# A change to a kernel

A Trainium2 kernel in raw Bass. Each change is traced through the code before it is run; then its result is given, and at the end why.

## The inputs

From the reference program:

~~~python
D_MODEL = 1024
BATCH = 1
SEQ = 512
DEPTH = 2
N_MIXERS = 2
PLE_DIM = 256
ATT_HEADS = 16
ATT_HEAD_DIM = 64
ATT_WIDTH = ATT_HEADS * ATT_HEAD_DIM
QUERY_BLOCK = 128
REC_HEADS = 8
REC_KEY_DIM = 128
REC_VAL_DIM = 128
REC_WIDTH = REC_HEADS * REC_KEY_DIM
REC_VWIDTH = REC_HEADS * REC_VAL_DIM
CHUNK = 64
N_ATT_LAYERS = (DEPTH + 1) // 2
N_REC_LAYERS = DEPTH // 2
EPS = 1e-6
DEPTH_2 = 1
HEAD_DIM = 64
N_HEADS_A = 8
N_HEADS_B = 8
WIDTH_A = N_HEADS_A * HEAD_DIM
WIDTH_B = N_HEADS_B * HEAD_DIM
ROPE_DIM = HEAD_DIM // 4
ROPE_THETA = 500000.0
IDX_HEADS = 8
IDX_DIM = 64
TOPK_MAX = 256
BLOCK_Q = 128
D_FF = 4 * D_MODEL
IN_SPLITS = (WIDTH_A, WIDTH_A, WIDTH_A,
             WIDTH_B, WIDTH_B, WIDTH_B,
             IDX_HEADS * IDX_DIM, IDX_DIM,
             IDX_HEADS,
             D_MODEL, D_MODEL)
IN_COLS = sum(IN_SPLITS)
_drawn_inputs = setup_inputs
def setup_inputs(seed=0):
    out = dict(first_inputs(seed))
    for name, value in second_inputs(seed + 1).items():
        if name != "x":
            out[name + "_2"] = value
    return out
def setup_inputs(seed=0):
    import zlib
    import numpy as np
    out = dict(_drawn_inputs(seed))
    spreads = {}
    factors = {'b_ada_2': 4.807, 'g_post_mix_2': 3.677, 'g_pre_ffn_2': 3.712, 'g_post_ffn_2': 3.82}
    for name, (base, spread) in spreads.items():
        noise = np.random.default_rng([zlib.crc32(name.encode()), seed]).standard_normal(out[name].shape)
        drawn = base * np.exp(spread * noise) if base else spread * noise
        out[name] = __import__('jax').numpy.asarray(drawn.astype(out[name].dtype))
    for name, factor in factors.items():
        out[name] = (out[name] * factor).astype(out[name].dtype)
    return out
~~~

## The kernel

This version passes the check below. Parts that the changes do not touch are left out, as marked.

~~~python
from contextlib import ExitStack
import numpy as np
import concourse.bass as bass
from concourse import mybir
P = 128
T = 512
TT = T // P
D = 1024
KT = D // P
G = 512
HD = 64
NEG = -3.0e38
# ... lines 13 to 17 left out
STK_DENSE = [(8, 0, 2, 1, 3, 2), (0, 3, 3, 2, 4, 4), (0, 3, 3, 2, 4, 4), (0, 3, 3, 2, 8, 0)]
GATE_A = [3, 7, 0, 4, 1, 5, 2, 6]
GATE_B = [3, 7, 0, 4, 1, 5, 2, 6]
# ... lines 21 to 28 stand in the diff
ALU = mybir.AluOpType
ACT = mybir.ActivationFunctionType
AX = mybir.AxisListType
# ... lines 32 to 38 left out
STAGES = [
    ("tv0", "AAAA", 2, 0, 0), ("v0", "AAAA", 2, 0, 0), ("fl0", "A", 0, 0, 0), ("q0", "A" * 8, 4, 0, 0), ("ka0", "AAAA", 2, 0, 0),
    ("ada_r", "A", 0, 0, 0), ("kb0", "AAAA", 2, 0, 0), ("ada_c", "A", 0, 0, 0), ("g0", "", 4, 0, 0),
# ... lines 42 to 45 left out
    ("b2", "A" * 8, 4, 0, 0), ("ga2", "", 4, 0, 0), ("gb2", "", 4, 0, 0), ("merge2", "A" * 16, 4, 16, 8),
# ... lines 47 to 55 left out
SLOTS = 3
def stk(i, e, u):
# ... lines 58 to 63 stand in the diff
    def mark(self, ins):
        self.n += 1
# ... lines 66 to 68 left out
    def after(self, ins):
        self.mark(ins)
        self.wait()
def build(nc, a):
    ctx = ExitStack()
    with ctx:
        def sb(name, shape, dt=F32):
# ... lines 76 to 83 left out
        feat = {x: slot[x][:, :].rearrange("p (k t) -> p k t", k=KT) for x in "ABCD"}
# ... lines 85 to 90 left out
        wk = nc.alloc_sbuf_tensor_at("work_hi", [P, KT, T], F32, offset=y_at)
# ... lines 92 to 106 left out
        mask = sb("causal_mask", [P, T])
# ... lines 108 to 112 left out
        ident = sb("ident", [P, P])
# ... lines 114 to 123 left out
        sel_neg = sb("head_select_neg", [P, 16], F32R)
# ... lines 125 to 151 left out
        stk_sp = [[feat["A"][:, 3 * e, :], feat["A"][:, 3 * e + 1, :], (wk, wl)[e][:, 6, :]] for e in range(2)]
# ... lines 153 to 158 left out
        r_sc = [wk[:, 4 + e, :] for e in range(2)]
        def gate1(tile):
            return wk[:, 6 + tile, :] if tile < 2 else feat["A"][:, tile - 2, :]
        r_f2 = wk[:, 0:4, :].rearrange("p a (b c) -> p (a b) c", b=2)
        r_tree = wl[:, 0:4, :].rearrange("p a (b c) -> p (a b) c", b=2)
        r_kt = [wl[:, 4 + e, 0:384] for e in range(2)]
        r_st = [[wl[:, 4 + e, 384:512]] + [wl[:, 6, (2 * e + j) * P:(2 * e + j + 1) * P] for j in range(2)] for e in range(2)]
        r_junk = wl[:, 7, 0:2 * P]
# ... lines 167 to 175 stand in the diff
        w_split, w_ready, w_free = sem("w_split"), sem("w_ready"), sem("w_free")
        bank_full, free = sem("bank_full"), {"A": sem("free_act"), "D": sem("free_dve")}
# ... lines 178 to 181 left out
        S = {}
        def sg(name):
            if name not in S:
                S[name] = sem(name)
            return S[name]
        def emptied(n):
            return free[WHO[n]], WHO[:n + 1].count(WHO[n])
# ... lines 189 to 226 left out
        by_tiles("g0")
# ... lines 228 to 240 left out
        by_tiles("ga2")
# ... lines 242 to 260 left out
        def _(sp):
# ... lines 262 to 275 left out
            def load_beside(w, c0):
                for t in range(4):
                    s = slot_of()
                    sp.dma_start(beside_r[s], cols(w, c0 + t * 256, 256, kn=KT)).then_inc(w_landed[s], 16)
# ... lines 280 to 287 left out
            first = [2 * D, 2 * D + G, 0, G, D, D + G]
# ... lines 289 to 343 left out
        def _(pool):
# ... lines 345 to 358 left out
        def _(pe):
            def wait_bank(n):
                if n >= 8:
                    pe.wait_ge(*emptied(n - 8))
# ... lines 363 to 429 left out
            def norm_and_values(name, ready):
                n0, c, _, _ = BASE[name]
                def part(m, ch, k0=0, kn=4):
# ... lines 433 to 437 left out
                for ch in range(2):
                    for m in range(2):
                        if m == 0:
                            pe.wait_ge(w_ready, c + (ch - 1))
                        if ch == 0:
                            pe.wait_ge(*emptied(n0 + TV_T[m] + 1))
                            wait_bank(n0 + TV_V[m])
                        if (ch, m) == (1, 1):
                            part(1, 1, 0, 1)
                            turn(n0 + TV_T[2], 2, tok["D"], (ready, 3))
                            part(1, 1, 1, 3).then_inc(bank_full, 1)
                        elif ch == 1:
                            part(m, ch).then_inc(bank_full, 1)
# ... lines 451 to 453 left out
                for m in range(2, 4):
                    pe.wait_ge(*emptied(n0 + TV_T[m] + 1))
                    wait_bank(n0 + TV_V[m])
                    mm = part(m, 0)
                    if m == 3:
                        mm.then_inc(w_free, 1)
                    part(m, 1).then_inc(bank_full, 1)
            def beside(x, tile, k):
                c = BASE[x][1] + tile // 2
                cut = slice(tile % 2 * P, tile % 2 * P + P)
                if k == 0:
                    pe.wait_ge(sg(x + "_free"), tile + 1)
                    pe.wait_ge(w_ready, c - 1)
                w_h, w_l = beside_h[c % SLOTS][:, k, cut], beside_l[c % SLOTS][:, k, cut]
                pe.matmul(ps[:, 7, :], w_h, xh[:, k, :], start=k == 0, stop=False)
                pe.matmul(ps[:, 7, :], w_h, xl[:, k, :], start=False, stop=False)
                mm = pe.matmul(ps[:, 7, :], w_l, xh[:, k, :], start=False, stop=k == 7)
                if k == 7:
                    mm.then_inc(sg(x + "_full"), 1)
# ... lines 473 to 487 stand in the diff
                            if not bias:
                                mm.then_inc(sg(x + "_scores"), 1)
                        if bias:
                            for e in range(2):
# ... lines 492 to 520 stand in the diff
                pe.wait_ge(sg("v_lo"), k + 1)
                for m in range(TT):
                    mm = three(bank(n0 + m), k // 4, k % 4, xh, xl, k, m, False, k == 0, k == KT - 1)
                    if k == KT - 1:
# ... lines 525 to 527 left out
            def row_of_roots(ch, m):
                if ch == 0 and m == 0:
                    pe.wait_ge(const_in, 16)
                    pe.wait_ge(*emptied(n0))
                    for t in range(TT):
                        mm = pe.matmul(ps[:, 0, t * P:t * P + P], stat[:, 32 + t:33 + t].broadcast_to([P, P]), ident[:, :], start=True, stop=True)
# ... lines 534 to 559 left out
            pe.wait_ge(*emptied(BASE["ada_r"][0]))
            wait_bank(n)
            picks = ident[:, :].rearrange("p (q r) -> p r q", q=4)
            for c in range(4):
                mm = pe.matmul(bank(n)[:, 8 * c:8 * c + 8], ada_rows[:, c * P:c * P + P], picks[:, 0:2, :], start=True, stop=True)
# ... lines 565 to 571 stand in the diff
                       tile_ready=None if l else lambda m: (sg("fox_out"), 8 if m == 3 else 7),
                       between=last_pair_turned if l else None)
                if l == 0:
                    pe.wait_ge(sg("g0_free"), KT + 1)
                n = BASE[f"pt{l}"][0]
                pe.wait_ge(sg("p_in"), 16 * (l + 1))
                for k in range(2):
                    wait_bank(n + k)
                    for t in range(TT):
                        tr = pe.transpose(bank(n + k)[:, t * P:t * P + P], tok_p[:, t, k * P:k * P + P], ident[:, :])
                    tr.then_inc(bank_full, 1)
                if l == 1:
# ... lines 584 to 586 left out
                    pe.transpose(bank(n)[:, 0:P], small[:, 0:P], ident[:, :]).then_inc(bank_full, 1)
                groups(f"outb{l}", 1, False, act_h=yh, act_l=yl)
                n0, c0, _, _ = BASE[f"mid{l}"]
                pe.wait_ge(*emptied(BASE[f"pt{l}"][0] + 1))
# ... lines 591 to 595 left out
                group_by_halves(BASE[f"pg{l}"][0] + 4, BASE[f"pg{l}"][1] + 2, xh, xl, last=gate_bank(l, 7),
                                ahead_of_last=lambda: first_turns(f"tv{l + 1}", sg(f"tv{l + 1}_xn")))
# ... lines 598 to 626 left out
            pe.wait_ge(*emptied(n - 5))
            pe.sem_inc(sg("rec_full"), 2)
            for i in range(4):
                q_, k_ = [feat["A"][:, 2 * i + e, :] for e in range(2)], [feat["C"][:, 2 * i + e, :] for e in range(2)]
                if i < 2:
                    pe.wait_ge(sg("f_ready"), 2 if i == 0 else KT)
                for s in range(8):
                    if (i, s) == (0, 1):
                        pe.wait_ge(*emptied(n - 2))
                        pe.wait_ge(*emptied(n - 1))
                    for e in range(2):
# ... lines 638 to 644 left out
                        for j in range(TT):
                            for b in range(0, P, w if s < 6 else 2 * w):
                                ks, qs = j * P + b, j * P + b + (w if s > 5 else 0)
# ... lines 648 to 687 left out
            def permuted(n, m, matrix, src):
                pe.wait_ge(*emptied(m))
# ... lines 690 to 695 left out
            n, c, _, _ = BASE["qi2"]
# ... lines 697 to 715 left out
            n, c, _, _ = BASE["vb2"]
            for m in range(TT):
# ... lines 718 to 728 left out
                for q in range(1, TT):
                    kw = (q + 1) * P
                    for e in range(2):
                        wait_bank(n + 2 * q + e - 1)
                    for e in range(2):
                        hs = slice(HD * e, HD * e + HD)
                        pe.matmul(bank(n + 2 * q + e - 1)[:, 0:kw], feat["A"][hs, m, q * P:q * P + P], ki_raw[hs, 0:kw],
                                  start=True, stop=True).then_inc(bank_full, 1)
                n += 7
            n0, c0, u0, _ = BASE["qka2"]
            for g in range(2):
                rope_group(n0 + 8 * g, c0 + 2 * g)
            n0, c0, _, _ = BASE["b2"]
# ... lines 742 to 748 stand in the diff
                return ps[:, 3 * e + u, o + (t0 - j) * P:o + (TT - j) * P]
            def stick_scores(i, j, stop):
                qs, ks = feat["D"][:, i, :], feat["D"][:, 4 + i, :]
                for e in range(2):
                    hs = slice(HD * e, HD * e + HD)
                    mm = pe.matmul(unit_bank(e, j, j), ks[hs, j * P:j * P + P], qs[hs, j * P:T], start=True, stop=stop)
# ... lines 755 to 772 left out
            def stick_beside(i, block):
                first = sum(STK_DENSE[i][:block])
                for unit in range(first, first + STK_DENSE[i][block]):
                    beside("gb2", 2 * i + unit // 8, unit % 8)
            def stick_output(i):
                if i > 0:
                    pe.wait_ge(sg("stk_out"), i)
                for j in range(TT):
                    for e in range(2):
                        hs, v0 = slice(HD * e, HD * e + HD), G + i * P + HD * e
# ... lines 783 to 791 left out
            pe.wait_ge(sg("ga2_free"), KT + 1)
# ... lines 793 to 810 left out
            n0, c0, _, _ = BASE["merge2"]
# ... lines 812 to 817 left out
            n0, c, _, _ = BASE["norm3"]
# ... lines 819 to 828 left out
            pe.wait_ge(*emptied(n0 + 3))
# ... lines 830 to 834 left out
            pe.wait_ge(*emptied(n0 + 7))
# ... lines 836 to 842 left out
            n, c, _, _ = BASE["ffn"]
# ... lines 844 to 854 left out
        def _(act):
            A = Chain(act, act_self)
            highs = [0]
            def high(c):
# ... lines 859 to 863 left out
                act.activation(wh[s][:, 0:kn, :], raw[s][:, 0:kn, :], ACT.Copy).then_inc(w_split, 1)
            def high_after(name, d=0):
                high(BASE[name][1] + d + 2)
            def empty(n, dst, func=ACT.Copy, **kw):
                act.wait_ge(bank_full, n + 1)
                act.activation(dst, ps[:, n % 8, :], func, **kw).then_inc(free["A"], 1)
# ... lines 870 to 873 left out
            def square(name, src, total, to=None):
# ... lines 875 to 878 left out
                act.activation(to, src, ACT.Square, scale=1.0 / 32.0, accum_out=total).then_inc(sg(name + "_squared"), 1)
                squares.append((sg(name + "_squared"), 1 + sum(x[0] is sg(name + "_squared") for x in squares)))
            def add_eps(name, x):
                act.wait_ge(*squares[-1])
                act.activation(x, x, ACT.Identity, bias=eps).then_inc(sg(name + "_eps"), 1)
            def root(name, dst, x, bias):
                act.wait_ge(*squares[-1])
                act.activation(dst, x, ACT.Sqrt, bias=bias).then_inc(sg(name + "_root"), 1)
# ... lines 887 to 889 left out
            def turned(name, n, t):
                for b in range(2):
                    act.wait_ge(bank_full, n + b + 1)
                    act.activation(xh[:, 4 * b:4 * b + 4, t * P:t * P + P], ps[:, (n + b) % 8, :].rearrange("p (k c) -> p k c", k=4),
                                   ACT.Copy).then_inc(sg(name + "_hi"), 1)
# ... lines 895 to 915 left out
            def out_and_ple(l):
# ... lines 917 to 929 left out
                for k in range(2):
                    act.wait_ge(bank_full, n + k + 1)
                    act.activation(p_h[:, k, :], ps[:, (n + k) % 8, :], ACT.Copy).then_inc(sg(f"pt{l}_hi"), 1)
                if l == 1:
                    n = BASE["modt"][0]
                    act.wait_ge(bank_full, n + 1)
                    act.activation(mod_rows, ps[0:48, n % 8, 0:P], ACT.Copy).then_inc(free["A"], 1)
                    act.wait_ge(*emptied(n))
# ... lines 938 to 955 left out
                else:
# ... lines 957 to 959 left out
                    act.dma_start(wki, a["c_w_ki"].rearrange("p (k n) -> p k n", k=KT)).then_inc(sg("ki_in"), 16)
                n0, _, u0, _ = BASE[f"pg{l}"]
                name = f"tv{l + 1}"
                def gate(m):
                    empty_to_ev(gate_bank(l, m), u0 + m, ACT.Sigmoid)
# ... lines 965 to 970 left out
                for m in range(8):
                    if m == 4:
                        high_after(f"pg{l}", 2)
                    if m == 7:
                        turned(name, BASE[name][0] + TV_T[0], 0)
                        turned(name, BASE[name][0] + TV_T[1], 1)
                        high_after(f"pg{l}", 3)
                    gate(m)
                    if m == 1:
                        high_after(f"pg{l}", 1)
# ... lines 981 to 988 left out
                square_of_half(7)
                norm_and_values(name, (lambda m: tok["D"][:, m, 0:G]) if l == 0 else (lambda m: tok["C"][:, m, 0:G]))
# ... lines 991 to 1018 stand in the diff
                act.wait_ge(sg("g0_full"), tile + 1)
                act.activation(g, ps[:, 7, :], ACT.Copy, scale=0.5).then_inc(sg("g0_free"), 1)
# ... lines 1021 to 1023 left out
            act.dma_start(ident[:, :], a["c_ident"]).then_inc(const_in, 16)
# ... lines 1025 to 1027 left out
            for k in range(KT):
                act.wait_ge(sg(f"first_in{k // 2}"), 32 if k % 4 < 2 else 16)
                act.activation(xh[:, k, :], x_cols[:, k, :], ACT.Copy, scale=gain0[:, k:k + 1]).then_inc(sg("first_hi"), 1)
                if k % 4 == 2:
                    act.wait_ge(w_landed[k // 4], 16)
                act.activation(wh[k // 4][:, k % 4, :], raw[k // 4][:, k % 4, :], ACT.Copy).then_inc(sg("first_hi"), 1)
            highs[0] = 2
            act.dma_start(wfl, a["c_w_fl"].rearrange("p (k n) -> p k n", k=KT)).then_inc(sg("fl_in"), 16)
            act.dma_start(mask[:, :], a["c_mask"]).then_inc(late_in, 16)
# ... lines 1037 to 1053 left out
            empty(n, feat["B"][:, 6, :], ACT.Identity, bias=bfc)
            act.wait_ge(*emptied(n))
            act.preload_act_table_set("natural_log_exp_and_others")
            A.after(act.activation(feat["B"][:, 7, :], feat["B"][:, 6, :], ACT.Abs))
            A.after(act.activation(feat["B"][:, 7, :], feat["B"][:, 7, :], ACT.Exp, scale=-1.0))
            act.activation(feat["B"][:, 7, :], feat["B"][:, 7, :], ACT.Ln, bias=1.0).then_inc(sg("fl_ln"), 1)
            act.preload_act_table_set("exp_and_others")
            empty_groups("q0", 2, lambda m: feat["A"][:, m, :], scale=HD ** -0.5)
            act.wait_ge(sg("fox_bias"), 1)
            empty_groups("ka0", 1, lambda m: feat["B"][:, m, :])
            high_after("kb0", 0)
# ... lines 1065 to 1067 left out
            act.wait_ge(bank_full, n + 1)
            act.activation(msum.rearrange("p (i c) -> p c i", c=4), ps[:, n % 8, 0:32].rearrange("p (c i) -> p c i", c=4), ACT.Copy)\
# ... lines 1070 to 1076 stand in the diff
            empty_groups("v1", 1, lambda m: tok["D"][:, m, G:D])
            n0, _, u0, _ = BASE["fq1"]
            for m in range(8):
                if m % 4 == 0:
                    high_after("fq1", m // 2)
                empty_to_ev(n0 + m, u0 + m, ACT.Sigmoid)
                if m % 4 == 3:
                    high_after("fq1", m // 2)
            empty_groups("fq1", 1, lambda m: feat["A"][:, m, :], skip=8)
            act.wait_ge(sg("f_ready"), KT)
            act.dma_start(ev[:, 0, 0:192], a["c_levels"]).then_inc(sg("level_in"), 16)
            act.wait_ge(sg("last_sums"), 1)
            act.activation(ada_rows, ps[:, BASE["ada_l"][0] % 8, :], ACT.Copy).then_inc(sg("rows_moved"), 1)
# ... lines 1090 to 1100 left out
            for i in range(4):
# ... lines 1102 to 1110 left out
                for e in range(2):
                    act.wait_ge(sg("kd_turned"), 2 * i + (e + 1))
                    act.activation(r_kt[e], ps[:, 3 + e, 0:384], ACT.Copy).then_inc(sg("kd_copied"), 1)
# ... lines 1114 to 1123 left out
                act.activation(r, r, ACT.Sqrt, bias=eps, scale=1.0 / P).then_inc(sg("o_root"), 1)
# ... lines 1125 to 1145 left out
            n, _, u, _ = BASE["qi2"]
# ... lines 1147 to 1154 left out
            for m in range(TT):
                empty(n + 7 * m, tok["C"][:, m, G:D])
                if m == 1:
                    high_after("vb2", 0)
                for j in range(6):
# ... lines 1160 to 1163 left out
                    kw = (j // 2 + 2) * P
                    act.activation(idx_r[b % 4][:, 0:kw], ps[:, (n + 7 * m + j + 1) % 8, 0:kw], ACT.Relu).then_inc(free["A"], 1)
            high_after("vb2", 1)
            act.wait_ge(sg("idx_acc"), 24)
            rope_group("qka2", 0, lambda m: feat["B"][:, m, :], HD ** -0.5)
            rope_group("qka2", 1, lambda m: feat["B"][:, 4 + m, :], 1.0)
            empty_groups("b2", 1, lambda m: feat["D"][:, m, :], scale=HD ** -0.5)
            act.wait_ge(ev_free, BASE["qka2"][2] + 12)
            empty_groups("b2", 1, lambda m: feat["D"][:, 4 + m, :], skip=4)
# ... lines 1173 to 1179 stand in the diff
            def stick_logs(i, u):
                w = STK_COLS[u]
# ... lines 1182 to 1184 left out
                for e in range(2):
                    act.wait_ge(sg("stk_abs"), stk(i, e, u))
                    act.activation(stk_sp[e][u][:, 0:w], stk_sp[e][u][:, 0:w], ACT.Exp, scale=-1.0).then_inc(sg("stk_exp"), 1)
                for e in range(2):
                    act.wait_ge(sg("stk_exp"), stk(i, e, u))
                    act.activation(stk_sp[e][u][:, 0:w], stk_sp[e][u][:, 0:w], ACT.Ln, bias=1.0).then_inc(sg("stk_ln"), 1)
            def stick_weights(i, u):
                w = STK_COLS[u]
                for e in range(2):
                    act.wait_ge(sg("stk_arg"), stk(i, e, u))
                    act.activation(stk_at[e][u][:, 0:w], ps[:, 3 * e + u, 0:w], ACT.Exp).then_inc(sg("stk_att"), 1)
# ... lines 1196 to 1214 left out
            n0, _, u0, _ = BASE["merge2"]
# ... lines 1216 to 1260 left out
            n, c, u, _ = BASE["norm3"]
# ... lines 1262 to 1265 left out
            n, c, u, _ = BASE["ffn"]
# ... lines 1267 to 1277 left out
            for m in range(8):
                half, t = divmod(m, 4)
                act.wait_ge(*emptied(n + m))
# ... lines 1281 to 1288 left out
        def _(dve):
# ... lines 1290 to 1319 left out
                V.mark(dve.tensor_tensor(tok["D"][:, t, cut], h[:, t, cut], g[:, cut], ALU.mult))
# ... lines 1321 to 1333 left out
                    dve.tensor_tensor(tok["B"][:, m, 0:G], ps[:, (n + m) % 8, :], grow[:, 0:G], ALU.mult).then_inc(free["D"], 1)
            def gain_of_second_half(l, m):
                n = BASE[f"outb{l}"][0] + m
                dve.wait_ge(sg(f"outb{l}_squared"), m + 1)
                V.mark(dve.tensor_tensor(tok["B"][:, m, G:D], ps[:, n % 8, :], grow[:, G:D], ALU.mult))
                dve.wait_ge(sg(f"outb{l}_root"), m + 1)
                V.wait()
                dve.reciprocal(stat[:, 12 + m:13 + m], stat[:, 12 + m:13 + m]).then_inc(free["D"], 1)
            def new_rows(l, m):
                dve.wait_ge(*emptied(BASE[f"outb{l}"][0] + m))
                dve.scalar_tensor_tensor(out=h[:, m, :], in0=tok["B"][:, m, :], scalar=stat[:, 12 + m:13 + m], in1=h[:, m, :],
                                         op0=ALU.mult, op1=ALU.add).then_inc(sg(f"post{l}"), 1)
# ... lines 1346 to 1348 left out
            def out_and_ple(l):
# ... lines 1350 to 1353 left out
                    dve.tensor_tensor(p_l[:, k, :], ps[:, (n + k) % 8, :], p_h[:, k, :].bitcast(F32), ALU.subtract).then_inc(free["D"], 1)
# ... lines 1355 to 1358 left out
                n0, _, u0, _ = BASE[f"pg{l}"]
                name = f"tv{l + 1}"
                g, s_ = g_row, s_row if l else None
                def add_gated(m):
                    half, t = divmod(m, 4)
                    dve.wait_ge(*emptied(gate_bank(l, m)))
                    e = ev[:, (u0 + m) % 4, :]
                    hh = h[:, t, half * G:half * G + G]
                    V.after(dve.tensor_tensor(e, e, tok["A"][:, t, half * G:half * G + G], ALU.mult))
# ... lines 1368 to 1405 left out
                roots(2)
                unit_rows(name, 2, g, s_)
# ... lines 1408 to 1447 stand in the diff
                g, w = feat["A"][:, i, :], feat["B"][:, i, :]
                dve.wait_ge(sg("g0_tanh"), i + 1)
                V.after(dve.scalar_tensor_tensor(out=g, in0=w, scalar=1.0, in1=g, op0=ALU.add, op1=ALU.mult))
            def split_of_fox(i):
                w = feat["B"][:, i, :]
# ... lines 1453 to 1459 stand in the diff
                for n in range(first, last):
                    acc = ada_acc[n]
                    for c in (2 * n, 2 * n + 1):
                        dve.wait_ge(sg(f"ada_landed{c % 3}"), 16 * (c // 3 + 1))
                        for k in range(4):
# ... lines 1465 to 1468 left out
                            else:
                                V.after(dve.scalar_tensor_tensor(out=acc, in0=w, scalar=s, in1=acc, op0=ALU.mult, op1=ALU.add))
# ... lines 1471 to 1474 left out
            def modulation_columns(first, last, sums):
# ... lines 1476 to 1502 left out
            for m in range(TT):
                dve.wait_ge(sg("tv0_root"), m + 1)
                dve.reciprocal(stat[:, 32 + m:33 + m], stat[:, 32 + m:33 + m]).then_inc(sg("tv0_inv"), 1)
# ... lines 1506 to 1525 left out
            V.after(dve.tensor_copy(lbc[:, 0:2, :], lb_in))
            V.after(dve.tensor_tensor(lbc[:, 2, :], lbc[:, 0, :], lbc[:, 1, :], ALU.max))
            dve.tensor_tensor(lbc[:, 3, :], lbc[:, 0, :], lbc[:, 2, :], ALU.subtract)
# ... lines 1529 to 1535 stand in the diff
            V.after(dve.tensor_tensor(lbc[:, 0, :], lbc[:, 3, :], lbc[:, 4, :], ALU.add))
            V.after(dve.reciprocal(lbc[:, 1, :], lbc[:, 0, :]))
            V.after(dve.tensor_tensor(lbc[:, 3, :], lbc[:, 3, :], lbc[:, 1, :], ALU.mult))
            V.after(dve.tensor_tensor(lbc[:, 4, :], lbc[:, 4, :], lbc[:, 1, :], ALU.mult))
            V.after(dve.tensor_tensor(lbc[:, 1, :], lbc[:, 3, :], lbc[:, 4, :], ALU.add))
            V.after(dve.tensor_tensor(lbc[:, 1, :], lbc[:, 1, :], lbc[:, 3, :], ALU.subtract))
            V.after(dve.tensor_scalar(lbc[:, 0, :], lbc[:, 1, :], -1.0, 1.0, ALU.mult, ALU.add))
            V.after(dve.tensor_scalar(lbc[:, 5, :], lbc[:, 0, :], -1.0, None, ALU.mult))
            modulation(8, 12)
            dve.wait_ge(*emptied(BASE["ada_c"][0]))
            modulation_columns(0, 32, msum)
            n0, _, u0, _ = BASE["fq1"]
            for m in range(8):
                dve.wait_ge(*emptied(n0 + m))
                e = ev[:, (u0 + m) % 4, :]
                V.mark(dve.tensor_scalar(feat["B"][:, m, :], e, lbc[:, 0, m:m + 1], lbc[:, 1, m:m + 1], ALU.mult, ALU.add))
# ... lines 1552 to 1566 left out
            dve.sem_inc(free["D"], 1)
# ... lines 1568 to 1570 left out
            def invert(i):
                dve.wait_ge(sg("o_root"), i + 1)
                dve.reciprocal(stat2[:, 8 * i:8 * i + 8], stat2[:, 8 * i:8 * i + 8]).then_inc(sg("o_inverse"), 1)
# ... lines 1574 to 1577 left out
                dve.scalar_tensor_tensor(out=feat["B"][:, k, :], in0=ps[:, b, :], scalar=ocol[:, 0:1], in1=gate1(k),
                                         op0=ALU.mult, op1=ALU.mult).then_inc(sg("o_gated"), 1)
            def split_output(k):
                dve.wait_ge(sg("o_gated"), k + 1)
                V.after(dve.tensor_copy(yh[:, k, :], feat["B"][:, k, :]))
                dve.tensor_tensor(yl[:, k, :], feat["B"][:, k, :], yh[:, k, :].bitcast(F32), ALU.subtract).then_inc(sg("rec_split"), 1)
# ... lines 1584 to 1588 left out
                        dve.tensor_tensor(q_[e], q_[e], feat["B"][:, 2 * i + e, :], ALU.mult).then_inc(sg("lev_qk"), 1)
# ... lines 1590 to 1638 left out
            def rope_tile(n, u, dst):
                dve.wait_ge(*emptied(n))
# ... lines 1641 to 1646 left out
            n, _, u, _ = BASE["qi2"]
            ki_sin, turned = feat["A"][:, 4, :], ps[:, (n + 9) % 8, :].rearrange("p (t c) -> p t c", t=TT)
# ... lines 1649 to 1652 left out
            dve.sem_inc(free["D"], 3)
            V.after(dve.tensor_tensor(ki_raw, ki_raw, ki_sin, ALU.add))
            dve.sem_inc(sg("ki_ready"), 1)
            def index_sums(m):
                for j in range(6):
                    b, q, hh = 6 * m + j, j // 2 + 1, 2 * m + j % 2
                    kw = (q + 1) * P
                    strip = isc[:, KOFF[q]:KOFF[q] + kw]
                    dve.wait_ge(*emptied(BASE["vb2"][0] + 7 * m + j + 1))
# ... lines 1662 to 1667 left out
                rope_tile(n + b, u + m, feat["A"][:, m, :])
# ... lines 1669 to 1672 left out
            def choose(q):
                kw = (q + 1) * P
                strip, w, e = isc[:, KOFF[q]:KOFF[q] + kw], tw[:, 0:kw], eq[:, 0:kw]
# ... lines 1676 to 1683 left out
            def compare(q):
                kw = (q + 1) * P
                strip, w, e = isc[:, KOFF[q]:KOFF[q] + kw], tw[:, 0:kw], eq[:, 0:kw]
                V.after(dve.tensor_scalar(e, strip, m8[:, 7:8], None, ALU.is_equal))
                V.after(dve.tensor_scalar(w, strip, m8[:, 7:8], None, ALU.is_gt))
                V.after(dve.tensor_reduce(stat[:, 24:25], w, AX.X, ALU.add))
                V.after(dve.tensor_scalar(stat[:, 25:26], stat[:, 24:25], -1.0, float(TOPK), ALU.mult, ALU.add))
            def keep_ties(q):
                kw = (q + 1) * P
                strip, w, e = isc[:, KOFF[q]:KOFF[q] + kw], tw[:, 0:kw], eq[:, 0:kw]
                V.after(dve.tensor_tensor_scan(strip, e, e, 0.0, ALU.add, ALU.bypass))
                V.after(dve.scalar_tensor_tensor(out=e, in0=strip, scalar=stat[:, 25:26], in1=e, op0=ALU.is_le, op1=ALU.mult))
                V.after(dve.tensor_tensor(w, w, e, ALU.add))
                V.after(dve.tensor_scalar(strip, w, 1.0, -NEG, ALU.subtract, ALU.mult))
            V.after(dve.tensor_copy(isc[:, 0:P], mask[:, 384:512]))
            choose(1)
            n, _, u, _ = BASE["qka2"]
            for m in range(4):
                rope_tile(n + 4 + m, u + m, feat["B"][:, m, :])
            choose(2)
            for m in range(4):
# ... lines 1705 to 1716 stand in the diff
            attention("top", 4, lambda q: isc[:, KOFF[q]:KOFF[q] + (q + 1) * P], top_s, output_of_top, last_strip)
            dve.sem_inc(sg("gb2_free"), 1)
            def diagonals(x, u):
                return x[:, 0:384].rearrange("p (a c) -> p a c", c=P)[:, 0:3:2, :] if u == 2 else x[:, 0:P].unsqueeze(1)
            def each(mask_, u):
                return mask_.unsqueeze(1).broadcast_to([P, 2 if u == 2 else 1, P])
            def stick_masks(i, u):
                for e in range(2):
                    dve.wait_ge(sg("stk_r"), stk(i, e, u))
                    x = diagonals(ps[:, 3 * e + u, :], u)
                    dve.tensor_tensor(x, x, each(strict_neg, u), ALU.add).then_inc(sg("stk_arg"), 1)
# ... lines 1728 to 1738 left out
                dve.tensor_copy(ev[:, second, :] if i == 0 else feat["D"][:, i - 1 + 4 * second, :], ps[:, 7, :]).then_inc(sg("gb2_free"), 1)
# ... lines 1740 to 1757 left out
                        dve.tensor_copy(feat["D"][:, 3 + 4 * j, :], ev[:, j, :]).then_inc(sg("gb2_moved"), 1)
# ... lines 1759 to 1763 left out
            n0, _, u0, s0 = BASE["merge2"]
            for g in range(4):
                for m in range(4):
                    k = 4 * (g // 2) + m
                    dve.wait_ge(*emptied(n0 + 4 * g + m))
                    dve.wait_ge(sg("gates"), KT + k + 1 if g % 2 else m + 1 if g == 0 else KT + 4)
# ... lines 1770 to 1773 left out
                        V.after(dve.tensor_tensor(e, e, feat["D"][:, GATE_B[k], :], ALU.mult))
# ... lines 1775 to 1795 left out
            def squared_relu(n, u, s, i):
                for m in range(4):
                    dve.wait_ge(*emptied(n + m))
# ... lines 1799 to 1802 left out
            n, _, u, s = BASE["ffn"]
            for i in range(1, 9):
# ... lines 1805 to 1807 left out
                if i > 0:
                    for m in range(8 if i < 8 else 4):
# ... lines 1810 to 1812 left out
                            dve.tensor_copy(y, ps[:, (n + m) % 8, :]).then_inc(free["D"], 1)
                        else:
                            dve.wait_ge(*emptied(n + m - (12 if i < 8 else 8)))
                            dve.tensor_tensor(y, y, ps[:, (n + m) % 8, :], ALU.add).then_inc(free["D"], 1)
# ... lines 1817 to 1819 left out
            for t in range(TT):
                dve.wait_ge(*emptied(n + t))
                V.after(dve.tensor_tensor(tok["D"][:, t, 0:G], tok["B"][:, t, 0:G], grow[:, 0:G], ALU.mult))
            for t in range(TT):
# ... lines 1824 to 1826 left out
                dve.tensor_tensor(y, y, ps[:, (n + m) % 8, :], ALU.add).then_inc(free["D"], 1)
                dve.wait_ge(*emptied(n + m))
                V.mark(dve.tensor_tensor(tok["D"][:, t, G:D], y, grow[:, G:D], ALU.mult))
                dve.wait_ge(sg("post3_root"), t + 1)
                V.after(dve.reciprocal(stat[:, 12 + t:13 + t], stat[:, 12 + t:13 + t]))
                dve.scalar_tensor_tensor(out=h[:, t, :], in0=tok["D"][:, t, :], scalar=stat[:, 12 + t:13 + t], in1=h[:, t, :],
                                         op0=ALU.mult, op1=ALU.add).then_inc(sg("final"), 1)
# ... lines 1834 to 1893 left out
~~~

## The check

Each version is built for the chip and then run in the instruction-level simulator with its race detector on. The run must end, and the outputs must be finite and agree with the reference within bounds. A version can fail by a data race, a semaphore race, a deadlock, NaN or inf, wrong values, a read of memory that it has not written, or a refusal by the build. The simulator fills memory that was never written with NaN and refuses most reads of bytes that still belong to an earlier tile.

## Change 1, to the kernel above

~~~diff
--- before.py
+++ after.py
@@ -21,8 +21,11 @@
 TREE = {4: 0, 8: 128, 16: 192, 32: 224, 64: 240, 128: 248}
 KOFF = [0, 128, 384, 768]
 REC_UNITS = [(0, 1), (2, 3), (4, 5), (6, 7), (8,), (9, 10), (11, 12), (13,)]
-SPREAD = {4: [(), (0, 1, 2), (3, 4, 5), (6, 7)], 2: [(0, 1, 2), (3, 4, 5, 6, 7)]}
-LAST_SPREAD = {4: [(0,), (1, 2), (3,), (4,), (5,), (6, 7)], 2: [(0,), (1, 2), (3, 4), (5, 6, 7)]}
+ATT_ROWS = [[(1, 0), (0, 256)], [(2, 0)], [(3, 0)]]
+ATT_COLS = [384, 384, 512]
+ATT_COUNT = [4, 6, 8]
+FOX_DENSE = [5, 3] + 5 * [3, 2, 3] + 8 * [2]
+TOP_DENSE = [5, 3] + 3 * [4, 4, 8] + [4, 4]
 F32 = mybir.dt.float32
 F32R = mybir.dt.float32r
 I32 = mybir.dt.int32
@@ -58,6 +61,10 @@
     return 6 * i + 2 * (2 - u) + e + 1
 def gate_bank(l, m):
     return BASE[f"tv{l + 1}"][0] + TV_G if m == 7 else BASE[f"pg{l}"][0] + m
+def rows_of_steps(t):
+    return 8 * (t // 3) + ATT_COUNT[t % 3]
+def tiles_behind(dense, t):
+    return sum(dense[:t + 2]) // KT
 class Chain:
     def __init__(self, eng, sem):
         self.eng, self.sem, self.n = eng, sem, 0
@@ -167,9 +174,9 @@
         r_near = [wl[:, 7, (2 + e) * P:(3 + e) * P] for e in range(2)]
         bias_k = nc.alloc_sbuf_tensor_at("bias_k", [P, T], F32R, offset=at["D"] + 2048 * 4)
         fox_s = [[ev[:, e, :], ev[:, 2 + e, :], feat["D"][:, 5 + e, :]] for e in range(2)]
-        fox_p = [[feat["D"][:, 2 * j + e, :] for j in range(2)] for e in range(2)]
+        fox_p = feat["D"][:, 0:2, :]
         top_s = [[ev[:, e, :], ev[:, 2 + e, :], wl[:, 4 + e, :]] for e in range(2)]
-        top_p = [[wk[:, 4 + 2 * j + e, :] for j in range(2)] for e in range(2)]
+        top_p = wk[:, 4:6, :]
         nmax, esum, rsum = stat[:, 16:24], stat[:, 48:56], stat[:, 56:64]
         ps = ctx.enter_context(nc.psum_tensor("banks", [P, 8, 512], F32))
         w_landed = [sem(f"w_landed{s}") for s in range(SLOTS)]
@@ -473,15 +480,15 @@
             def all_banks_free(name):
                 for n in range(BASE[name][0] - 8, BASE[name][0]):
                     pe.wait_ge(*emptied(n))
-            def attention(x, pairs, bias, side, probs, turned, q_of, k_of, v_of):
-                steps, per = 4 * pairs, pairs // 2
-                for t in range(steps + 3):
-                    if t < steps:
-                        i, q = divmod(t, 4)
+            def attention(x, pairs, bias, side, dense, probs, turned, q_of, k_of, v_of, ahead=None):
+                steps, unit = 3 * pairs, [0]
+                def scores(t):
+                    i, r = divmod(t, 3)
+                    if t >= 2:
+                        pe.wait_ge(sg(x + "_max"), rows_of_steps(t - 2))
+                    for q, c in ATT_ROWS[r]:
                         kw = (q + 1) * P
-                        banks = [ps[:, 2 * e + t % 2, 0:kw] for e in range(2)]
-                        if t >= 2:
-                            pe.wait_ge(sg(x + "_max"), 2 * (t - 1))
+                        banks = [ps[:, 2 * (t % 2) + e, c:c + kw] for e in range(2)]
                         for e in range(2):
                             hs = slice(HD * e, HD * e + HD)
                             mm = pe.matmul(banks[e], q_of(i)[hs, q * P:q * P + P], k_of(i)[hs, 0:kw], start=True, stop=not bias)
@@ -492,29 +499,41 @@
                                 hs = slice(HD * e, HD * e + HD)
                                 pe.matmul(banks[e], sel_neg[hs, 2 * i + e:2 * i + e + 1].broadcast_to([HD, P]), bias_k[hs, 0:kw],
                                           start=False, stop=True).then_inc(sg(x + "_scores"), 1)
-                    if 2 <= t < steps + 2:
-                        b = t - 2
-                        for e in range(2):
-                            pe.wait_ge(sg(x + "_norm"), 2 * b + (e + 1))
-                            if b >= 1:
-                                pe.wait_ge(sg(x + "_evac"), 2 * b + e - 1)
-                            for j in range(b % 4 + 1):
-                                mm = pe.transpose(ps[:, 4 + e, j * P:j * P + P], probs[e][b % 3][:, j * P:j * P + P], ident[:, :])
-                            mm.then_inc(sg(x + "_turned"), 1)
-                    if t >= 3:
-                        b = t - 3
-                        i, q = divmod(b, 4)
-                        if q == 0 and i >= 1:
-                            pe.wait_ge(sg(x + "_out"), i)
-                        pe.wait_ge(sg(x + "_evac"), 2 * b + 2)
+                def turns(t):
+                    pe.wait_ge(sg(x + "_norm"), rows_of_steps(t))
+                    for e in range(2):
+                        for c in range(0, ATT_COLS[t % 3], P):
+                            mm = pe.transpose(ps[:, 4 + e, c:c + P], probs[e][t % 3][:, c:c + P], ident[:, :])
+                    mm.then_inc(sg(x + "_turned"), 1)
+                def sums(t):
+                    i, r = divmod(t, 3)
+                    if r == 0 and i >= 1:
+                        pe.wait_ge(sg(x + "_out"), i)
+                    pe.wait_ge(sg(x + "_evac"), t + 1)
+                    for q, c in ATT_ROWS[r]:
                         for j in range(q + 1):
                             for e in range(2):
                                 mm = pe.matmul(ps[HD * e:HD * e + HD, 6, q * P:q * P + P], v_of(j, 2 * i + e),
-                                               turned[e][b % 2][:, j * P:j * P + P], start=j == 0, stop=j == q)
+                                               turned[:, e, c + j * P:c + j * P + P], start=j == 0, stop=j == q)
+                    if r == 2:
                         mm.then_inc(sg(x + "_summed"), 1)
-                    last = t - (steps - per)
-                    for k in SPREAD[per][t % per] if last < 0 else LAST_SPREAD[per][last] if last < per + 2 else ():
-                        beside(side, min(t // per, KT - 1), k)
+                def units(n):
+                    for _ in range(n):
+                        beside(side, *divmod(unit[0], KT))
+                        unit[0] += 1
+                scores(0)
+                scores(1)
+                units(dense[0])
+                for t in range(steps):
+                    if t > 0:
+                        sums(t - 1)
+                    if t + 2 < steps:
+                        scores(t + 2)
+                    turns(t)
+                    if ahead and t == steps - 1:
+                        ahead()
+                    units(dense[t + 1])
+                sums(steps - 1)
             n0 = BASE["tv0"][0]
             for k in range(KT):
                 pe.wait_ge(sg("x_lo"), k + 1)
@@ -565,7 +584,7 @@
             mm.then_inc(bank_full, 1)
             all_banks_free("outa0")
             pe.wait_ge(sg("fox_bias"), 1)
-            attention("fox", 8, True, "g0", fox_s, fox_p, lambda i: feat["A"][:, i, :], lambda i: feat["B"][:, i, :],
+            attention("fox", 8, True, "g0", FOX_DENSE, fox_s, fox_p, lambda i: feat["A"][:, i, :], lambda i: feat["B"][:, i, :],
                       lambda j, hd: tok["C"][:, j, HD * hd:HD * hd + HD])
             def out_and_ple(l):
                 groups(f"outa{l}", 1, False, act_h=yh, act_l=yl, ready=(sg("rec_split" if l else "fox_split"), 0),
@@ -742,7 +761,7 @@
             for g in range(2):
                 group(n0 + 4 * g, c0 + 2 * g, True)
             all_banks_free("merge2")
-            attention("top", 4, False, "ga2", top_s, top_p, lambda i: feat["B"][:, i, :], lambda i: feat["B"][:, 4 + i, :],
+            attention("top", 4, False, "ga2", TOP_DENSE, top_s, top_p, lambda i: feat["B"][:, i, :], lambda i: feat["B"][:, 4 + i, :],
                       lambda j, hd: tok["C"][:, j, HD * hd:HD * hd + HD])
             def unit_bank(e, j, t0):
                 u, o = STK_UNIT[j]
@@ -991,28 +1010,35 @@
             def beside(x, tile, dst):
                 act.wait_ge(sg(x + "_full"), tile + 1)
                 act.activation(dst, ps[:, 7, :], ACT.Copy).then_inc(sg(x + "_free"), 1)
-            def attention(x, pairs, side, probs, turned, emptied):
-                steps, per = 4 * pairs, pairs // 2
-                for t in range(steps + 2):
-                    if t % per == 0 and 0 < t < steps:
-                        emptied(t // per - 1)
-                    if t % per == 1 and t // per % 2 == 0 and t > 1:
-                        high_after(side, t // per // 2 - 1)
-                    if t < steps:
+            def attention(x, pairs, side, dense, probs, turned, emptied, ahead_of_last=None):
+                steps = 3 * pairs
+                def exps(t):
+                    for q, c in ATT_ROWS[t % 3]:
                         for e in range(2):
-                            x_, c = probs[e][t % 3][:, 0:(t % 4 + 1) * P], 2 * (t % 4) + e
-                            act.wait_ge(sg(x + "_max"), 2 * t + (e + 1))
-                            act.activation(x_, x_, ACT.Exp, scale=-1.0, bias=nmax[:, c:c + 1], accum_out=esum[:, c:c + 1])\
+                            x_, k = probs[e][t % 3][:, c:c + (q + 1) * P], 2 * q + e
+                            exped[0] += 1
+                            act.wait_ge(sg(x + "_max"), exped[0])
+                            act.activation(x_, x_, ACT.Exp, scale=-1.0, bias=nmax[:, k:k + 1], accum_out=esum[:, k:k + 1])\
                                .then_inc(sg(x + "_exp"), 1)
-                    if t >= 2:
-                        b = t - 2
-                        kw = (b % 4 + 1) * P
-                        for e in range(2):
-                            act.wait_ge(sg(x + "_turned"), 2 * b + (e + 1))
-                            if b >= 2:
-                                act.wait_ge(sg(x + "_summed"), b - 1)
-                            act.activation(turned[e][b % 2][:, 0:kw], ps[:, 4 + e, 0:kw], ACT.Copy).then_inc(sg(x + "_evac"), 1)
-                emptied(KT - 1)
+                def gate_tiles(first, last):
+                    for tile in range(first, last):
+                        if ahead_of_last and tile == KT - 1:
+                            ahead_of_last()
+                        emptied(tile)
+                        if tile % 2:
+                            high_after(side, tile // 2)
+                exped = [0]
+                exps(0)
+                exps(1)
+                for t in range(steps):
+                    if t > 0:
+                        gate_tiles(tiles_behind(dense, t - 2), tiles_behind(dense, t - 1))
+                    act.wait_ge(sg(x + "_turned"), t + 1)
+                    w = ATT_COLS[t % 3]
+                    act.activation(turned[:, :, 0:w], ps[:, 4:6, 0:w], ACT.Copy).then_inc(sg(x + "_evac"), 1)
+                    if t + 2 < steps:
+                        exps(t + 2)
+                gate_tiles(tiles_behind(dense, steps - 2), KT)
                 act.wait_ge(sg(side + "_free"), KT + 1)
             def gate_of_fox(tile):
                 g, th = feat["A"][:, tile, :], feat["B"][:, tile, :]
@@ -1070,7 +1096,7 @@
                .then_inc(free["A"], 1)
             high_after("kb0", 1)
             act.sem_inc(sg("g0_free"), 1)
-            attention("fox", 8, "g0", fox_s, fox_p, gate_of_fox)
+            attention("fox", 8, "g0", FOX_DENSE, fox_s, fox_p, gate_of_fox)
             act.wait_ge(sg("lb_sub"), 1)
             act.activation(lbc[:, 3:5, :], lbc[:, 3:5, :], ACT.Exp).then_inc(sg("lb_exp"), 1)
             out_and_ple(0)
@@ -1173,7 +1199,7 @@
             act.dma_start(grow[:, 0:512], a["c_stick"]).then_inc(sg("tri_in"), 16)
             act.sem_inc(sg("ga2_free"), 1)
             act.preload_act_table_set("natural_log_exp_and_others")
-            attention("top", 4, "ga2", top_s, top_p, lambda tile: beside(
+            attention("top", 4, "ga2", TOP_DENSE, top_s, top_p, lambda tile: beside(
                 "ga2", tile, feat["A"][:, tile, :] if tile < 2 else feat["B"][:, GATE_A[tile], :]))
             for j in range(2):
                 A.after(act.activation(feat["B"][:, GATE_A[j], :], feat["A"][:, j, :], ACT.Copy))
@@ -1408,40 +1434,52 @@
                 unit_rows(name, 3, g, s_)
                 lows(name, n + TV_T[2], 2)
                 lows(name, n + TV_T[3], 3)
-            def attention(x, pairs, strip, probs, output, beside=None, gate=None, split=None):
-                steps = 4 * pairs
-                for t in range(steps + 4):
-                    if beside:
-                        beside(t)
-                    done = t // 4 - 1 if t >= 7 and t % 4 == 3 else None
+            def attention(x, pairs, strip, probs, output, ahead, gate=None, split=None):
+                steps, maxed, normed = 3 * pairs, [0], [0]
+                def maxima(t):
+                    for q, c in ATT_ROWS[t % 3]:
+                        kw = (q + 1) * P
+                        for e in range(2):
+                            k = 2 * q + e
+                            maxed[0] += 1
+                            dve.wait_ge(sg(x + "_scores"), maxed[0])
+                            dve.tensor_tensor_reduce(probs[e][t % 3][:, c:c + kw], ps[:, 2 * (t % 2) + e, c:c + kw], strip(q), -1.0,
+                                                     -NEG, ALU.add, ALU.min, nmax[:, k:k + 1]).then_inc(sg(x + "_max"), 1)
+                def normalised(t):
+                    ks = [2 * q + e for q, _ in ATT_ROWS[t % 3] for e in range(2)]
+                    a, b = min(ks), max(ks) + 1
+                    dve.wait_ge(sg(x + "_exp"), rows_of_steps(t))
+                    V.after(dve.reciprocal(rsum[:, a:b], esum[:, a:b]))
+                    for q, c in ATT_ROWS[t % 3]:
+                        for e in range(2):
+                            x_, k = probs[e][t % 3][:, c:c + (q + 1) * P], 2 * q + e
+                            dve.tensor_scalar(x_, x_, rsum[:, k:k + 1], None, ALU.mult).then_inc(sg(x + "_norm"), 1)
+                maxima(0)
+                maxima(1)
+                ahead(0)
+                normalised(0)
+                ahead(1)
+                for t in range(steps):
+                    if t + 2 < steps:
+                        maxima(t + 2)
+                    done = t // 3 - 1 if t % 3 == 0 and t > 0 else None
                     if done is not None:
-                        if gate and t > steps:
+                        if gate:
                             gate(done)
                         output(done)
-                    if t < steps:
-                        for e in range(2):
-                            c = 2 * (t % 4) + e
-                            kw = (t % 4 + 1) * P
-                            dve.wait_ge(sg(x + "_scores"), 2 * t + (e + 1))
-                            if t >= 3:
-                                dve.wait_ge(sg(x + "_turned"), 2 * t + (e - 5))
-                            dve.tensor_tensor_reduce(probs[e][t % 3][:, 0:kw], ps[:, 2 * e + t % 2, 0:kw], strip(t % 4), -1.0,
-                                                     -NEG, ALU.add, ALU.min, nmax[:, c:c + 1]).then_inc(sg(x + "_max"), 1)
-                    if 1 <= t <= steps:
-                        b = t - 1
-                        c = 2 * (b % 4)
-                        dve.wait_ge(sg(x + "_exp"), 2 * b + 2)
-                        V.after(dve.reciprocal(rsum[:, c:c + 2], esum[:, c:c + 2]))
-                        for e in range(2):
-                            x_ = probs[e][b % 3][:, 0:(b % 4 + 1) * P]
-                            dve.tensor_scalar(x_, x_, rsum[:, c + e:c + e + 1], None, ALU.mult).then_inc(sg(x + "_norm"), 1)
-                    if gate and t >= 6 and t % 4 == 2 and t < steps:
-                        gate(t // 4 - 1)
+                    if t + 1 < steps:
+                        normalised(t + 1)
                     if split and done is not None:
                         split(done)
+                if gate:
+                    gate(pairs - 1)
+                ahead(2)
+                output(pairs - 1)
+                if split:
+                    split(pairs - 1)
             def gated_output_of_fox(i):
                 g, w = feat["A"][:, i, :], feat["B"][:, i, :]
-                dve.wait_ge(sg("fox_summed"), 4 * i + 4)
+                dve.wait_ge(sg("fox_summed"), i + 1)
                 V.after(dve.tensor_tensor(w, ps[:, 6, :], g, ALU.mult))
                 dve.sem_inc(sg("fox_out"), 1)
             def gate_of_fox(i):
@@ -1453,7 +1491,7 @@
                 V.after(dve.tensor_copy(yh[:, i, :], w))
                 dve.tensor_tensor(yl[:, i, :], w, yh[:, i, :].bitcast(F32), ALU.subtract).then_inc(sg("fox_split"), 1)
             def output_of_top(i):
-                dve.wait_ge(sg("top_summed"), 4 * i + 4)
+                dve.wait_ge(sg("top_summed"), i + 1)
                 V.after(dve.tensor_copy(yh[:, i, :], ps[:, 6, :]))
                 dve.tensor_tensor(yl[:, i, :], ps[:, 6, :], yh[:, i, :].bitcast(F32), ALU.subtract).then_inc(sg("top_out"), 1)
             def modulation(first, last):
@@ -1529,7 +1567,7 @@
             dve.tensor_tensor(lbc[:, 4, :], lbc[:, 1, :], lbc[:, 2, :], ALU.subtract).then_inc(sg("lb_sub"), 1)
             modulation(0, 8)
             dve.wait_ge(late_in, 16)
-            attention("fox", 8, lambda q: mask[:, 384 - q * P:512], fox_s, gated_output_of_fox,
+            attention("fox", 8, lambda q: mask[:, 384 - q * P:512], fox_s, gated_output_of_fox, lambda part: None,
                       gate=gate_of_fox, split=split_of_fox)
             out_and_ple(0)
             dve.wait_ge(sg("lb_exp"), 1)
@@ -1705,12 +1743,11 @@
                 rope_tile(n + 12 + m, u + 4 + m, feat["B"][:, 4 + m, :])
             choose(3)
             dve.wait_ge(*emptied(BASE["merge2"][0] - 1))
-            def last_strip(step):
-                if step == 1:
+            def last_strip(part):
+                if part == 0:
                     compare(3)
-                if step == 3:
+                if part == 1:
                     keep_ties(3)
-                if step == 4:
                     dve.wait_ge(sg("tri_in"), 16)
                     V.after(dve.tensor_copy(stick[:, :], grow[:, 0:2 * P]))
                     dve.sem_inc(sg("tri_ready"), 1)
~~~

### Trace

1. Hunks in order.
 - Constants: the SPREAD tables go. ATT_ROWS, ATT_COLS, ATT_COUNT, FOX_DENSE and TOP_DENSE come in.
 - Helpers `rows_of_steps` and `tiles_behind`.
 - `fox_p` becomes D tiles 0 and 1, `top_p` becomes wk tiles 4 and 5, each single-buffered.
 - PE attention: three steps per pair, score banks `2*(t%2)+e`, turned banks 4 and 5, sums bank 6, beside bank 7.
 - Two PE calls gain the dense lists.
 - ACT attention: one evacuation per step over banks 4:6, gate tiles by `tiles_behind`; two calls change.
 - DVE attention: `maxima`, `normalised`, `ahead`; the wait on `_turned` goes and `_summed` thresholds become i+1.
 - `last_strip` is keyed by part.

2. Are the counts right? FOX_DENSE has 2+15+8 = 25 entries for 24 steps, and its sum is 8+40+16 = 64. TOP_DENSE has 2+9+2 = 13 entries for 12 steps, sum 8+48+8 = 64. `divmod(unit[0], KT)` covers tiles 0 to 7, k 0 to 7. `rows_of_steps` gives 4, 6, 8, 12, which equals two increments per row. `maxed` and `exped` walk rows in the same order (q=1 e0, e1, q=0 e0, e1) as PE increments `_scores`. Counts close.

3. Can `maxima(t+2)` overwrite probs slot (t+2)%3 while PE still transposes step t-1 from it? The explicit `_turned` wait was removed. `scores(t+2)` follows `sums(t-1)`, whose `pe.wait_ge(sg(x + "_evac"), t + 1)` asks for t evacuations, and ACT evacuates t-1 only after `_turned >= t`. DVE waits `_scores` of step t+2. The chain is closed.

4. Is the single `turned` buffer safe? ACT evacuation t waits `_turned >= t+1`. The increment sits on the last transpose of `turns(t)`, issued after `sums(t-1)`. The Trainium skill on TensorE states that matmuls start and complete in program order, so the reads of `sums(t-1)` are over. Banks 4 and 5 are rewritten only after evacuation t-1, awaited in `sums(t-1)`. Closed.

5. Shapes: at r=0 columns 0:256 hold row q=1 and 256:384 hold q=0, all written by DVE and then ACT, and `ATT_COLS` is 384. `turned[:, e, c+j*P:...]` reads 0:256 for q=1 and 256:384 for q=0. Output columns in bank 6 are still `q*P`. Groups there run one after another for each half of the partitions, so a later `start` does not cut an open group. Closed.

6. nmax, esum and rsum: step t+3 reuses the columns of step t. `maxima(t+3)` stands after `normalised(t+1)`, which waited for all exps through t+1. `exps(t+3)` waits on that max, after the reciprocal of step t was awaited by V. The rsum rewrite comes on the same queue steps later, with several V waits between. Closed.

7. Deadlock? PE loop t needs evac t (ACT loop t-1), max of t (DVE loop t-2), and norm of t (DVE loop t-1). ACT loop t gates only tiles finished in PE loop t-1. DVE loop t needs scores(t+2) and, when t%3 is 0, summed t//3, which `sums(t-1)` supplies earlier in PE loop t. For PE `sums(3)`, `_out >= 1` comes from DVE loop 3; PE loop 3 needs nothing from DVE later than the norm of step 3. Last trip, fox t=23: `tiles_behind(dense, 22)` = 62//8 = 7, and tile 7 is gated after the loop. DVE `gate(7)` waits for that, with nothing circular. Fox gate tile 1 is finished at PE loop 3 and used at DVE t=6; tile 6 is finished at loop 19 and used at t=21. Closed.

8. Do gate tiles overwrite live q or k? Fox tile i is written to A and B tile i. Tile 1 fills at the end of loop 3, after `scores(5)`; tile 5 at loop 15, after `scores(17)`. Top tile 2 goes to B tile 0 at loop 3, tile 4 to B1 at loop 6 (pair 1 ended with scores(5) in loop 3), tile 6 to B2 at loop 9 (pair 2 ended with scores(8) in loop 6). PE order plus the `_full` wait closes them.

9. `last_strip`: `keep_ties(3)` runs in `ahead(1)`, before `maxima(2)`, the first use of strip 3. The `tri_in` DMA is issued by ACT before its attention, so that wait can end. High-weight calls at odd tiles give d = 0, 1, 2, 3, the same four. Closed as far as the printed lines reach.

10. Score banks now hold two rows. At t=0, r=0, e=0: PE writes bank 0 columns 0:256 for q=1. In fox the bias matmul `start=False, stop=True).then_inc(sg(x + "_scores"), 1)` raises the semaphore to 1. After the bias for e=1, PE goes on with q=0: `banks = [ps[:, 2 * (t % 2) + e, c:c + kw] ...]` with c=256, kw=128, bank 0 again. DVE meanwhile meets `dve.wait_ge(sg(x + "_scores"), maxed[0])` with `maxed[0]` = 1 and reads `ps[:, 0, 0:256]`. Does anything keep the q=0 matmul out of bank 0 during that read? The only bank wait, `if t >= 2: pe.wait_ge(sg(x + "_max"), rows_of_steps(t - 2))`, stands before the row loop and covers step t-2. At t=0 there is none. Nothing orders the q=0 write against the q=1 read, either way.

11. Do disjoint columns excuse it? The PSUM page of the Trainium skill says that a TensorE write and a VectorE access to one bank and quadrant at once collide, disjoint columns included, and that the guard must be by bank. All 128 partitions are involved. The old form had one row per bank per step, hence no such pair. Elsewhere the code guards even reads against reads: `gain_of_second_half` waits on `outb_squared` before DVE reads the bank that ACT squares.

12. How often? Every r=0 step: t=0, 3, 6 and on to 21 in fox, and 0, 3, 6, 9 in top. In top `mm.then_inc` on the q=1 matmul releases DVE in the same way. Bytes do not overlap and `start` clears only bits after the q=1 group has ended, so values stay right if the overlap is tolerated. If DVE reaches the wait late, the two may miss each other in time. In steady state DVE can be waiting for these very scores.

13. Weighing: slots, counts, single-buffered probabilities and the cross-engine chains all close. The one fault is the unordered pair on one PSUM bank in `scores`/`maxima` at r=0. No order excludes it on any schedule, though its observation depends on the detector working by bank. The forecast is a PSUM bank conflict between PE and DVE, first in the fox attention.

Verdict before the run: it fails with a data race (chance of passing: 36 in 100).

### Result

The version failed with a data race.

~~~text
PsumBankConflict: PSUM bank conflict (core 0): DVE READ(banks) and the earlier PE WRITE(banks) both use PSUM bank 0, partitions 0-31, and nothing orders them: the earlier instruction is PE instruction #623 and engine DVE is only synchronized with PE instructions through #619.
Prior Instruction I-1614 :  PE Matmult out=[dt.float32@banks_set+256:[[4096, 128], [1, 128]]] in=[dt.float32r@bias_k_65_set:[[512, 64], [1, 128]], dt.float32r@head_select_neg_set:[[16, 64], [0, 128]]] start_tensor_calc=False stop_tensor_calc=True tile_size=(64, 128) tile_position=(0, 0)  update:S[fox_scores]++1
Current Instruction I-11764 : DVE TENSOR_TENSOR_REDUCE_ADD_MIN wait:S[fox_scores]>=1 out=[dt.float32@ev_set:[[2048, 128], [1, 256]], dt.float32@stat_set+18:[[64, 128], [1, 1]]] in=[dt.float32@banks_set:[[4096, 128], [1, 256]], dt.float32@causal_mask_set+256:[[512, 128], [1, 256]], 300000000000000000000000000000000000000, -1] isa_opcode=174 verify=True op_name=TENSOR_TENSOR_REDUCE_ADD_MIN rd1_en=True subdim=0 shape=CustomDveShape.TTSS imm2=0.0 row=1 perf_max=0 stateful=False 
~~~

## Trying a fix

Step 10 found this: instruction #623 is the q=0 bias matmul into bank 0 from column 256, while `TENSOR_TENSOR_REDUCE_ADD_MIN` starts at `fox_scores` >= 1 and is ordered only through #619. DVE must wait for the whole step's rows, in fox and top alike.

~~~diff
--- before.py
+++ after.py
@@ -1436,12 +1436,11 @@
                 lows(name, n + TV_T[3], 3)
             def attention(x, pairs, strip, probs, output, ahead, gate=None, split=None):
-                steps, maxed, normed = 3 * pairs, [0], [0]
+                steps = 3 * pairs
                 def maxima(t):
+                    dve.wait_ge(sg(x + "_scores"), rows_of_steps(t))
                     for q, c in ATT_ROWS[t % 3]:
                         kw = (q + 1) * P
                         for e in range(2):
                             k = 2 * q + e
-                            maxed[0] += 1
-                            dve.wait_ge(sg(x + "_scores"), maxed[0])
                             dve.tensor_tensor_reduce(probs[e][t % 3][:, c:c + kw], ps[:, 2 * (t % 2) + e, c:c + kw], strip(q), -1.0,
                                                      -NEG, ALU.add, ALU.min, nmax[:, k:k + 1]).then_inc(sg(x + "_max"), 1)
~~~

The wait now asks for 4, 6, 8, 12 and so on, so every PE write of a step precedes the first DVE read of its banks. The later rewrite is already held by `_max`. PE never waits for a step's maxima before finishing that step's scores, so no cycle arises. The remaining risk is a second fault behind the first, chiefly in left-out lines; the printed bank 4 to 7 hand-overs close. Chance of passing: 82 in 100.

The patched version passed the check.

The run bears out that waiting for every row of a step removes the conflict; the fox and top attentions both ran through in the simulator. "DVE must wait for the whole step's rows" is too strong: bank 0 takes only e=0, so at t=0 a count of 3 would do for its reads, and only those of bank 1 need 4. The patch cures the fault, giving up the overlap of e=0's read with e=1's matmuls, also at the steps with r=1 and r=2, where each bank takes one row and there was no such pair.

## Why change 1 failed

The deciding rule, in the message and the Trainium skill's PSUM page alike, goes by bank and quadrant, not by bytes. Before the change, the increment that released the DVE read was on the last matmul of the step into that bank. On a chip, overlapping accesses raise `PSUM_COLLISION` and readers mostly get wrong data, so harm is real when the two meet in time.

The trace in hindsight. Step 10 decided it, and step 11 supplied the rule by bank.

The failing result settles step 13's doubt whether the detector works by bank. It stopped in the fox attention, so the same pair in the top attention (step 12) was not shown to fail; the patched version passed with both covered by the same wait. Step 9 rested partly on left-out lines, as did step 11's aside that ACT squares the bank behind `outb_squared`.

To carry over. When a change packs a second matmul group into a PSUM bank, check that each access by another engine to the same bank and quadrant is ordered before or after each of the writes there, by the place of the increment, by the count awaited or by a wait of the writer, even where the columns are disjoint.
